# A change to a kernel

A Trainium2 kernel in raw Bass. Each change is traced through the code before it is run; then its result is given, and at the end why.

## The inputs

From the reference program:

~~~python
D_MODEL = 1024
BATCH = 1
SEQ = 256
DEPTH = 2
N_MIXERS = 2
N_CONV_LAYERS = (DEPTH + 1) // 2
N_ATTN_LAYERS = DEPTH // 2
D_FF = 2816
CONV_WIDTH = 3
HEAD_DIM = 64
N_HEADS = D_MODEL // HEAD_DIM
DILATION_GROUPS = ((128, 1), (512, 4), (2048, 16))
N_GROUPS = len(DILATION_GROUPS)
BLOCK = 128
N_BUCKETS = 32
MAX_EXACT = N_BUCKETS // 2
MAX_DISTANCE = 2048
RMS_EPS = 1e-6
NEG_INF = -1e30
DEPTH_2 = 1
RET_HEADS = 4
RET_DK = 128
RET_DV = D_MODEL // RET_HEADS
GDN_HEADS = 4
GDN_DK = 128
GDN_DV = D_MODEL // GDN_HEADS
CHUNK = 64
CONV_K = 4
N_GROUPS_2 = 4
EXPERTS_PER_GROUP = 4
TOP_K = 2
D_FF_EXPERT = 512
ROPE_BASE = 10000.0
NORM_EPS = 1e-6
L2_EPS = 1e-6
N_MOD = 6
RET_QK = RET_HEADS * RET_DK
RET_V = RET_HEADS * RET_DV
GDN_QK = GDN_HEADS * GDN_DK
GDN_V = GDN_HEADS * GDN_DV
IN_WIDTHS = (RET_QK, RET_QK, RET_V, RET_V, GDN_QK, GDN_QK, GDN_V, GDN_V, GDN_HEADS, GDN_HEADS, D_MODEL, D_MODEL)
D_IN = sum(IN_WIDTHS)
F32 = jnp.float32
_drawn_inputs = setup_inputs
def setup_inputs(seed=0):
    out = dict(first_inputs(seed))
    for name, value in second_inputs(seed + 1).items():
        if name != "x":
            out[name + "_2"] = value
    return out
def setup_inputs(seed=0):
    import zlib
    import numpy as np
    out = dict(_drawn_inputs(seed))
    spreads = {}
    factors = {'attn_q_gain': 7.848,
     'attn_k_gain': 7.566,
     'mod_b_2': 4.138,
     'norm_mix_w_2': 8.0,
     'gdn_a_log_2': 4.455,
     'gdn_dt_bias_2': 3.543,
     'gdn_norm_w_2': 8.0,
     'norm_ffn_w_2': 8.0,
     'b_group_2': 8.0,
     'b_router_2': 33.427}
    for name, (base, spread) in spreads.items():
        noise = np.random.default_rng([zlib.crc32(name.encode()), seed]).standard_normal(out[name].shape)
        drawn = base * np.exp(spread * noise) if base else spread * noise
        out[name] = jnp.asarray(drawn.astype(out[name].dtype))
    for name, factor in factors.items():
        out[name] = (out[name] * factor).astype(out[name].dtype)
    return out
~~~

## The kernel

This version passes the check below. Parts that the changes do not touch are left out, as marked.

~~~python
from contextlib import ExitStack
import numpy as np
import concourse.bass as bass
from concourse import mybir
F32 = mybir.dt.float32
F32R = mybir.dt.float32r
ALU = mybir.AluOpType
ACT = mybir.ActivationFunctionType
AX_X = mybir.AxisListType.X
P = 128
T = 256
TT = T // P
D = 1024
KT = D // P
D_FF = 2816
STEP_F = 256
N_FFN = D_FF // STEP_F
# ... lines 18 to 20 left out
HEADS, DH = 16, 64
ATT_G = 3
DILATION = ((128, 1), (512, 4), (2048, 16))
BUCKETS = 32
# ... lines 25 to 33 left out
U_CONV, U_ATT, U_MIX, U_OUT = 12, 36, 32, 4
U0 = {}
# ... lines 36 to 39 left out
    U0[_name] = _at
    _at += _n
COL = {}
# ... lines 43 to 45 left out
    COL[_name] = _at
# ... lines 47 to 49 left out
    COL[_name] = _at
    _at += _n
ROWS_B = _at - ROWS_A
N_COLS = _at
# ... lines 54 to 59 left out
BRIDGE_NORM, BRIDGE_TURN, BRIDGE_ATT = 12, 6, 12
LEVELS = 7
DIST = 384
def build(nc, a, out):
    with ExitStack() as ctx:
# ... lines 65 to 88 left out
        def S(name):
            name = COUNTER.get(name, name)
            if name not in sems:
                sems[name] = ctx.enter_context(nc.semaphore(name))
            return sems[name]
        def sb(name, shape, dt=F32, scope=ctx):
            return scope.enter_context(nc.sbuf_tensor(name, shape, dt))
        hi = [sb(f"hi{i}", [P, UNIT], F32R) for i in range(SPLIT)]
        lo = [sb(f"lo{i}", [P, UNIT], F32R) for i in range(SPLIT)]
        xT_hi = sb("xT_hi", [P, KT, T], F32R)
        xT_lo = sb("xT_lo", [P, KT, T], F32R)
# ... lines 100 to 107 left out
        val = w16[:, TT * D:2 * TT * D].rearrange("p (k t) -> p k t", k=KT)
        ps = ctx.enter_context(nc.psum_tensor("ps", [P, 8, 512], F32))
# ... lines 110 to 120 left out
        with ExitStack() as sc:
            FM = ffn_memory(sc, "ffn")
            rows_a, rows_b = sb("rows_a", [P, P], F32, sc), sb("rows_b", [P, P], F32, sc)
            zero = sb("zero", [P, D], F32, sc)
            onehot = sb("onehot", [BUCKETS, DIST], F32, sc)
            relb = sb("relb", [BUCKETS, ATT_G * HEADS], F32, sc)
            bmask = sb("bmask", [ATT_G * HEADS, DIST], F32, sc)
            bvec = sb("bvec", [ATT_G * HEADS, DIST], F32, sc)
            mod_raw = [sb(f"modraw{i}", [P, 4, 512], F32, sc) for i in range(2)]
            mod_part = sb("modpart", [P, 512], F32, sc)
            mod_acc = sb("modacc", [P, 4, 512], F32, sc)
# ... lines 132 to 138 left out
        with ExitStack() as sc:
            qT = sb("qT", [P, ATT_G, KT, T], F32, sc)
            kT = sb("kT", [P, ATT_G, KT, T], F32, sc)
            vt = sb("vt", [P, ATT_G, TT, D], F32, sc)
            with ExitStack() as s2:
                qnorm1 = sb("qnorm1", [P, TT, 512], F32, s2)
                hss = sb("hss", [P, TT * 8], F32, s2)
# ... lines 146 to 154 stand in the diff
                arec = sb("arec", [P, TT, HEADS], F32, s2)
        part = [w16[:, i * 1024:i * 1024 + 1024].rearrange("p (t n) -> p t n", t=TT) for i in range(4)]
        stage, sqr, qnorm = part[0:2], part[2], [part[3], qnorm1]
        att_o = xn
# ... lines 159 to 248 left out
        ident = sb("ident", [P, P])
        ones = sb("ones", [P, P])
        mirror = sb("mirror", [P, P])
        rw = sb("rw", [P, KT, 20])
        cols = sb("cols", [P, N_COLS])
        eps = sb("eps", [P, 1])
        root = sb("root", [P, 1])
# ... lines 256 to 272 left out
        def load_unit(sp, u, halves, it=None, per=0):
            if u >= RAW and raw_uses(u):
                last = raw_last(u)
                sp.wait_ge(S("lo_ready"), last + 1 if it is None else it * per + (last + 1))
# ... lines 277 to 281 left out
        def round_ahead(act, first, units=(0, 1)):
            for u in (first + i for i in units):
                round_unit(act, u)
                done.add(("a", u))
        def split_ahead(dve, first, units=(0, 1)):
            for u in (first + i for i in units):
                split_unit(dve, u)
                done.add(("s", u))
        def round_unit(act, u, it=None, per=0):
            if it is None and ("a", u) in done:
                return
            landed = 32 * (raw_uses(u) + 1)
            act.wait_ge(S(f"raw_loaded{raw_slot(u)}"), landed if it is None else it * (32 * per // RAW) + landed)
            if u >= SPLIT:
                act.wait_ge(S("pair_used"), u - SPLIT + 1 if it is None else it * per + (u - SPLIT + 1))
            nc.scalar.activation(hi[u % SPLIT][:, :], raw[raw_slot(u)][:, :], ACT.Copy).then_inc(S("hi_ready"), 1)
        def split_unit(dve, u, it=None, per=0):
            if it is None and ("s", u) in done:
                return
            dve.wait_ge(S("hi_ready"), u + 1 if it is None else it * per + (u + 1))
            nc.vector.tensor_tensor(lo[u % SPLIT][:, :], raw[raw_slot(u)][:, :], hi[u % SPLIT][:, :].bitcast(F32),
                                    ALU.subtract).then_inc(S("lo_ready"), 1)
        def pe_wait_unit(pe, u, it=None, per=0):
            pe.wait_ge(S("lo_ready"), u + 1 if it is None else it * per + (u + 1))
        def wait_used(eng, u, it=None, per=0):
            eng.wait_ge(S("pair_used"), u + 1 if it is None else it * per + (u + 1))
        def warm(n, bank):
            for _ in range(n):
                nc.tensor.matmul(ps[:, bank, 0:P], ones[:, :], ones[:, :], start=True, stop=True, skip_group_check=True)
# ... lines 311 to 314 left out
        def out_unit(pe, u, o_hi, o_lo, k0, first, last, it=None, per=0, between=None):
            pe_wait_unit(pe, u, it, per)
            w_hi = hi[u % SPLIT][:, :].rearrange("p (k n) -> p k n", k=2)
            w_lo = lo[u % SPLIT][:, :].rearrange("p (k n) -> p k n", k=2)
            order = [(k, t) for t in range(TT) for k in range(2)] if last else [(k, t) for k in range(2) for t in range(TT)]
            for step, (k, t) in enumerate(order):
                for n in range(2):
                    if between and (step, n) in between:
                        between[step, n]()
                    ts, ns = slice(t * P, t * P + P), slice(n * 512, n * 512 + 512)
                    last_mm = product(ps[:, ACC[2 * t + n], :], o_hi[:, k0 + k, ts], o_lo[:, k0 + k, ts],
                                      w_hi[:, k, ns], w_lo[:, k, ns], first and k == 0, last and k == 1)
# ... lines 327 to 339 stand in the diff
                               w_lo[:, k, :], kk == 0, kk == KT - 1)
                if by_tile and half == 0 and fresh:
                    if (t, k) == (0, 1):
                        turn_tile(pe, fresh, 1, 0)
                    if (t, k) == (1, 0):
                        turn_tile(pe, fresh, 0, 1)
                    if (t, k) == (1, 1):
                        turn_tile(pe, fresh, 1, 1)
            last.then_inc(S("pair_used"), 1)
        def feat_unit(pe, u, bank, turn=None):
# ... lines 350 to 352 left out
            for k in range(KT):
                wait_pair(pe, turn, k)
# ... lines 355 to 358 left out
            last.then_inc(S("pair_used"), 1)
# ... lines 360 to 368 left out
        def norm_sums_act(act, n):
            for t in range(TT):
                if n:
                    act.wait_ge(S("h_ready"), 4 * (n - 1) + 2 * t + 2)
                else:
                    act.wait_ge(S(f"x_loaded{t}"), 16)
                nc.scalar.activation(xn[:, t, :], h[:, t, :], ACT.Square, accum_out=ssq[:, t:t + 1]).then_inc(S("norm_sq"), 1)
        def norm_act(act, n):
            nc.scalar.activation(root[:, :], eps[:, :], ACT.Sqrt)
            for t in range(TT):
# ... lines 379 to 381 left out
                nc.scalar.activation(rms[:, t:t + 1], ssq[:, t:t + 1], ACT.Sqrt, bias=eps[:, 0:1], scale=1.0 / D).then_inc(S("norm_rms"), 1)
# ... lines 383 to 392 left out
        def turn_tile(pe, n, t, half):
# ... lines 394 to 396 left out
            else:
                pe.wait_ge(S(f"x_loaded{t}"), 16)
            if i == 3 or n == 0 and i == 2:
                pe.wait_ge(S("xT_ready"), XT_AT[TURN_OF[n]] + (4 if n == 0 and i == 3 else 2))
            for j in range(4):
                c = (4 * half + j) * P
# ... lines 403 to 409 stand in the diff
                    act.wait_ge(S("turned"), KT * TURN_OF[n] + 2 * i + pair + 1)
                    for j in (2 * pair, 2 * pair + 1):
                        k = 4 * half + j
# ... lines 413 to 420 stand in the diff
        def tile_dve(dve, n, half, t, gain):
            i, ts = TILE_PARTS.index((half, t)), slice(t * P, t * P + P)
            for pair in range(2):
                dve.wait_ge(S("turned_val"), KT * TURN_OF[n] + 2 * i + pair + 1)
# ... lines 425 to 432 left out
        def add_and_turn_dve(dve, n, last_unit, factor, gain, next_unit):
            split_ahead(dve, next_unit, (0,))
            add_tile(dve, last_unit, factor, 0)
            tile_dve(dve, n, 0, 0, gain)
            add_tile(dve, last_unit, factor, 1)
            tile_dve(dve, n, 0, 1, gain)
# ... lines 439 to 444 stand in the diff
        def turn_ahead(pe, n):
            return {(3, 0): lambda: turn_tile(pe, n, 0, 0)}
        TURN_BANK = {n: 0 if n in (5, 7) else 4 for n in (1, 5, 7, 8)}
        def turn_pe(pe, n, src, ready, counts):
            for t in range(TT):
                pe.wait_ge(S(ready), AT.get(ready, 0) + counts[t])
                for k in range(KT):
                    ins = nc.tensor.transpose(ps[:, TURN_BANK[n] + k // 2, (k % 2) * T + t * P:(k % 2) * T + t * P + P],
                                              src[:, t, k * P:k * P + P], ident[:, :])
                    if t == TT - 1:
                        ins.then_inc(S("turned"), 1)
        def turn_act(act, n, scale, shift):
            for k in range(KT):
                act.wait_ge(S("turned"), KT * n + 2 * (k // 2) + 2)
                src = ps[:, TURN_BANK[n] + k // 2, (k % 2) * T:(k % 2) * T + T]
                if scale is None:
                    ins = nc.scalar.activation(val[:, k, :], src, ACT.Copy)
                else:
# ... lines 463 to 470 stand in the diff
                nc.vector.tensor_tensor(xT_lo[:, k:k + 2, :], val[:, k:k + 2, :], xT_hi[:, k:k + 2, :].bitcast(F32),
                                        ALU.subtract).then_inc(S("xT_ready"), 1)
        def wait_pair(pe, n, k):
            if n is not None and k % 2 == 0:
                pe.wait_ge(S("xT_ready"), XT_AT[n] + k // 2 + 1)
# ... lines 476 to 491 left out
        def ffn_sp(sp, f, w_in, w_out, mod_src=None, mod_ring=None, mod_n=0):
# ... lines 493 to 510 left out
            def step(i, it):
# ... lines 512 to 515 left out
                if f.mod is not None and it is not None:
                    b = i - f.peel
                    sp.wait_ge(S(f"mod_free{b}"), it + mod_n * 4)
# ... lines 519 to 525 left out
        def ffn_act(act, f):
# ... lines 527 to 542 left out
            def inner_hi(j, it):
# ... lines 544 to 547 left out
                nc.scalar.activation(m["h_hi"][b][:, :, :].rearrange("p k t -> p (k t)"), ps[:, GU[b][0], :],
                                     ACT.Copy).then_inc(S("hid_hi"), 1)
            ffn_loop(act, f, step)
# ... lines 551 to 557 stand in the diff
                dve.wait_ge(S(f"mod_loaded{b}"), it * 32 + (mod_n * 128 + 32))
                for k in range(4):
                    kk = 4 * b + k
                    src = mod_ring[b][:, k, :]
                    if k:
                        dve.wait_ge(S("mod_sum"), it * 6 + (mod_n * 24 + 3 * b + k))
                    elif b:
                        dve.wait_ge(S("mod_free0"), it + (mod_n * 4 + 1))
                    if kk == 0:
                        ins = nc.vector.tensor_scalar(mod_part[:, :], src, cs[:, 0:1], None, ALU.mult)
                    else:
                        dst = mod_part[:, :] if kk < KT - 1 else mod_acc[:, bass.ds(it, 1), :].rearrange("p a n -> p (a n)")
                        ins = nc.vector.scalar_tensor_tensor(dst, src, cs[:, kk:kk + 1], mod_part[:, :], ALU.mult, ALU.add)
                    ins.then_inc(S("mod_sum" if k < 3 else f"mod_free{b}"), 1)
# ... lines 572 to 585 stand in the diff
                    dve.wait_ge(S("norm_rstd"), 2 * f.norm + 2)
                for t in range(TT):
# ... lines 588 to 604 left out
        def ffn_pe(pe, f, then=None, after_first=None):
# ... lines 606 to 632 left out
        def wait_acc(eng, last_unit, t):
            if t == 0:
                eng.wait_ge(S("acc_tile0"), LAST_OUT.index(last_unit) + 1)
            else:
                wait_used(eng, last_unit)
# ... lines 638 to 645 left out
        F0 = Ffn(U0["ffn0"], 0, N_FFN, FM, 0, mod=0)
        F1 = Ffn(U0["ffn1"], N_FFN, N_FFN, FM, 2, mod=1)
        F2 = Ffn(U0["ffn2"], 2 * N_FFN, N_FFN, FM, 3)
# ... lines 649 to 660 left out
        def mod_cols_dve(dve, n):
            dve.wait_ge(S("mod_turned"), n + 1)
            for v in range(2):
                b = COL["modb"] + MOD_PAIR[n][v] * KT
                nc.vector.tensor_tensor(modcol[:, 2 * n + v, :], ps[:, MOD_BANK[n], v * KT:v * KT + KT], cols[:, b:b + KT],
                                        ALU.add).then_inc(S("mod_cols"), 1)
            dve.wait_ge(S("mod_cols"), 2 * n + 2)
            b = COL[("nmix2", "nffn2")[n]]
            nc.vector.scalar_tensor_tensor(amix[:, n, :], modcol[:, 2 * n + 1, :], 1.0, cols[:, b:b + KT], ALU.add,
                                           ALU.mult).then_inc(S("mod_scale"), 1)
# ... lines 671 to 686 left out
        def gates_act(act):
            act.wait_ge(S("gate_sum"), 1)
            for c in range(4):
                nc.scalar.activation(gate_row[:, :, c * 256:c * 256 + 256], ps[:, ACC[c], :].rearrange("p (v n) -> p v n", v=2),
                                     ACT.Copy).then_inc(S("gate_row"), 1)
        def add_gated(dve, last_unit, v, tmp, n, banks=ACC):
# ... lines 693 to 700 left out
        def out_sp(sp, u0, w):
            src = w.rearrange("(k p) n -> p k n", p=P)
            for m in range(U_OUT):
                load_unit(sp, u0 + m, halves_k(u0 + m, src[:, 2 * m:2 * m + 2, :], 2))
        def out_act(act, u0):
            for m in range(U_OUT):
                round_unit(act, u0 + m)
# ... lines 708 to 717 stand in the diff
            for i in range(4):
                for part in range(3):
# ... lines 720 to 723 left out
        def conv_pe(pe, n):
# ... lines 725 to 730 left out
            for m in range(U_OUT):
                pe.wait_ge(S("conv_lo"), m + 1)
                out_unit(pe, U0["conv_out"] + m, y_hi, y_lo, 2 * m, m == 0, m == U_OUT - 1,
                         between=turn_ahead(pe, 2) if m == U_OUT - 1 else None)
        def conv_act(act):
            def copy(i):
# ... lines 737 to 739 left out
                nc.scalar.activation(c_sb[:, :, :].rearrange("p f t -> p (f t)"), ps[:, CB[i][1], :],
                                     ACT.Copy).then_inc(S("conv_c"), 1)
# ... lines 742 to 750 left out
        def conv_dve(dve):
            nc.vector.memset(vpad[:, :, 0:2], 0.0).then_inc(S("conv_pad"), 1)
            dve.wait_ge(S("conv_pad"), 1)
            def mix(i):
                wait_used(dve, U0["conv"] + 3 * i + 2)
                dve.wait_ge(S("conv_c"), i + 1)
                bank = ps[:, CB[i][2], :].rearrange("p (f t) -> p f t", f=2)
                nc.vector.tensor_tensor(vpad[:, :, 2:T + 2], c_sb[:, :, :], bank, ALU.mult).then_inc(S("conv_v"), 1)
# ... lines 759 to 771 left out
                bank = ps[:, CB[i][0], :].rearrange("p (f t) -> p f t", f=2)
                nc.vector.tensor_tensor(yval[:, :, :], cacc[:, :, :], bank, ALU.mult).then_inc(S("conv_y"), 1)
# ... lines 774 to 783 left out
            for m in range(U_OUT):
                split_unit(dve, U0["conv_out"] + m)
                if m == 1:
                    mix(3)
            add_and_turn_dve(dve, 2, U0["conv_out"] + 3, 1.0, cols[:, COL["ffn2"]:COL["ffn2"] + KT], U0["ffn1"])
# ... lines 789 to 795 stand in the diff
        def att_sp(sp):
            src = a["attn_w_qkv"].rearrange("o (k p) n -> p (o k) n", p=P)
            for ch in range(NCH):
# ... lines 799 to 802 left out
        def bias_pool(pool):
            pool.dma_start(onehot[:, :], a["onehot"]).then_inc(S("bias_in"), 16)
            pool.dma_start(relb[:, :], a["rel_bias"]).then_inc(S("bias_in"), 16)
            pool.dma_start(bmask[:, :], a["dist_mask"]).then_inc(S("bias_in"), 16)
            pool.dma_start(mirror[:, :], a["mirror"]).then_inc(S("mirror_in"), 16)
            pool.wait_ge(S("bias_masked"), 1)
# ... lines 809 to 824 stand in the diff
                src = bass.AP(bias_vec, hd * DIST, [[1, P], [HEADS * DIST, ATT_G], [1, T]])
                pool.dma_start(bt[hd % 2][:, :, :], src).then_inc(S(f"bias_tile{hd % 2}"), 16)
        def att_pe(pe, n):
            def turn(ch):
                q = qk_index(ch)
                pe.wait_ge(S("qk_norm"), q + 1)
                if q >= 2:
                    pe.wait_ge(S("qk_evac"), 2 * (q - 1))
                for pr in range(4):
                    for t in range(TT):
                        last = nc.tensor.transpose(ps[:, 4 + 2 * (q % 2) + pr // 2, (pr % 2) * T + t * P:(pr % 2) * T + t * P + P],
                                                   qnorm[q % 2][:, t, pr * P:pr * P + P],
# ... lines 837 to 856 stand in the diff
                    pe.wait_ge(S("att_rec"), 1)
                for g in range(ATT_G):
                    c = g * w
                    last = nc.tensor.matmul(ps[:, LOG[t] + c // 512, c % 512:c % 512 + w], qT[r:r + DH, g, pr, t * P:t * P + P],
                                            kT[r:r + DH, g, pr, 0:w], start=True, stop=True, skip_group_check=True)
                last.then_inc(S("att_score"), 1)
# ... lines 863 to 870 left out
            def values(s):
                hd, t = s // 2, s % 2
                pe.wait_ge(S(f"att_probT{t}"), hd + 1)
                if hd == 8 and t == 0:
                    pe.wait_ge(S("att_half"), 1)
                nb = t + 1
                for g in range(ATT_G):
                    for b in range(nb):
                        c = g * nb + b
                        last = nc.tensor.matmul(ps[:, O[t], (hd % 8) * DH:(hd % 8) * DH + DH], probT[t][:, c * P:c * P + P],
                                                vt[:, g, b, hd * DH:hd * DH + DH], start=(c == 0), stop=(c == ATT_G * nb - 1),
                                                skip_group_check=True)
                last.then_inc(S("att_value"), 1)
# ... lines 884 to 909 stand in the diff
                wait_used(act, u + 1)
                g, c = ch // 6, ch % 6
                q = qk_index(ch)
                if ch == 0:
                    act.wait_ge(S("norm_rstd"), 2 * n + 2)
                if is_qk(ch) and q >= 2:
                    act.wait_ge(S("qk_norm"), q - 1)
                for t in range(TT):
                    dst = stage[q % 2][:, t, :] if is_qk(ch) else vt[:, g, t, (c - 4) * 512:(c - 4) * 512 + 512]
                    nc.scalar.activation(dst, ps[:, 2 * (ch % 2) + t, :], ACT.Identity, scale=rstd[:, t:t + 1], bias=0.0).then_inc(S("qkv_copy"), 1)
                if is_qk(ch):
                    act.wait_ge(S("qkv_copy"), 2 * ch + 2)
                    if q:
                        act.wait_ge(S("qk_ss"), q)
                    nc.scalar.activation(sqr[:, :, :], stage[q % 2][:, :, :], ACT.Square).then_inc(S("qk_sq"), 1)
                    act.wait_ge(S("qk_ss"), q + 1)
                    nc.scalar.activation(hrms[:, :], hss[:, :], ACT.Sqrt, bias=eps[:, 0:1], scale=1.0 / DH).then_inc(S("qk_rms"), 1)
            for ch in range(NCH):
                round_unit(act, U0["att"] + 2 * ch)
# ... lines 929 to 935 stand in the diff
                act.wait_ge(S("att_nmax"), s + 1)
# ... lines 937 to 942 stand in the diff
                hd, t = s // 2, s % 2
                if s + 1 < 2 * HEADS:
                    exp(s + 1)
                if t == 0:
# ... lines 947 to 955 stand in the diff
                dve.wait_ge(S("qk_sq"), q + 1)
# ... lines 957 to 963 left out
                if q >= 2:
                    dve.wait_ge(S("qk_turned"), q - 1)
# ... lines 966 to 969 left out
            def evac(ch):
                g, c, q = ch // 6, ch % 6, qk_index(ch)
                dve.wait_ge(S("qk_turned"), q + 1)
                dst = qT if c < 2 else kT
                gain = COL["qgain" if c < 2 else "kgain"] + g
                for half in range(2):
                    k0 = 4 * (c % 2) + 2 * half
                    nc.vector.tensor_scalar(dst[:, g, k0:k0 + 2, :].rearrange("p k t -> p (k t)"), ps[:, 4 + 2 * (q % 2) + half, :],
                                            cols[:, gain:gain + 1], None, ALU.mult).then_inc(S("qk_evac"), 1)
# ... lines 979 to 986 left out
            def logits(s):
                hd, t = s // 2, s % 2
                w = P * (t + 1)
                dve.wait_ge(S("att_score"), s + 1)
# ... lines 991 to 997 stand in the diff
                dve.wait_ge(S("att_logit"), s + 1)
                nc.vector.tensor_scalar(namax[:, s % 4:s % 4 + 1], amax[:, s % 4:s % 4 + 1], -1.0, None, ALU.mult).then_inc(S("att_nmax"), 1)
            def half_out(hf):
# ... lines 1001 to 1012 stand in the diff
            logits(1)
            for s in range(2 * HEADS):
                if s - 1 in AHEAD:
                    split_ahead(dve, U0["att_out"], (AHEAD.index(s - 1),))
                if s + 2 < 2 * HEADS:
                    logits(s + 2)
                if s % 2:
# ... lines 1020 to 1031 stand in the diff
        def row(i, n=8):
            return sm[:, i, 0:n]
# ... lines 1034 to 1078 left out
        def const_wait(eng):
            eng.wait_ge(S("mix_const"), 144)
# ... lines 1081 to 1084 left out
        def chunk_half(pe, j, pair):
# ... lines 1086 to 1100 left out
            if pair == 1:
                last.then_inc(S("pair_used"), 1)
# ... lines 1103 to 1350 left out
        def mix_proj_act(act):
# ... lines 1352 to 1381 left out
            def post(c):
# ... lines 1383 to 1817 left out
        def merge(dve, hf):
            dve.wait_ge(S("sig_used"), 5 + hf)
# ... lines 1820 to 1822 left out
        def merged_lo_dve(dve, hf):
            for b in range(2):
                ks = slice(4 * hf + 2 * b, 4 * hf + 2 * b + 2)
                dve.wait_ge(S("mo_hi"), 2 * hf + b + 1)
                nc.vector.tensor_tensor(xT_lo[:, ks, :].rearrange("p k t -> p (k t)"), ps[:, 2 + b, :],
                                        xT_hi[:, ks, :].rearrange("p k t -> p (k t)").bitcast(F32), ALU.subtract).then_inc(S("mo_lo"), 1)
# ... lines 1829 to 1887 left out
                             (io4[:, :], a["iota4"])):
                pool.dma_start(dst, src).then_inc(S("router_const"), 16)
# ... lines 1890 to 1895 stand in the diff
            pool.wait_ge(S("h_ready"), 28)
            for dst, src in ((strict[:, :], a["strict"]), (slot_no[:, :], a["slot_no"]), (moe_cols[:, :], a["moe_cols"])):
# ... lines 1898 to 1951 left out
        def router_act(act):
            act.wait_ge(S("router_const"), 80)
            nc.scalar.activation(rw_hi[:, :, :], rw[:, :, :], ACT.Copy).then_inc(S("rw_hi"), 1)
        def moe_act(act):
            u0 = U0["moe"]
# ... lines 1957 to 1962 left out
            for t in range(TT):
                act.wait_ge(S("x_turned"), AT["x_turned"] + t + 1)
                for c in range(2):
                    nc.scalar.activation(xtok_hi[:, t, c * 512:c * 512 + 512], ps[:, 4 + 2 * t + c, :], ACT.Copy).then_inc(S("xtok_hi"), 1)
            round_unit(act, GUU[1])
            def gathered(m, f):
                if f % 2 == 0:
                    act.wait_ge(S("fill_hi_mm"), fill_no(m, f))
                    nc.scalar.activation(xg_hi(m)[:, f:f + 2, :].rearrange("p k s -> p (k s)"), ps[:, fill_bank(m, f), :],
                                         ACT.Copy).then_inc(S("fill_hi"), 1)
# ... lines 1973 to 1978 left out
            def inner_hi(b):
                act.wait_ge(S("e_turned"), b + 1)
                nc.scalar.activation(inner(e_hi, hid0_hi, b), ps[:, 6, :].rearrange("p (k s) -> p k s", k=4), ACT.Copy).then_inc(S("e_hi"), 1)
# ... lines 1982 to 2051 left out
        def moe_dve(dve):
            u0 = U0["moe"]
# ... lines 2054 to 2258 left out
        def moe_pe(pe):
# ... lines 2260 to 2308 left out
            def turn(b):
                pe.wait_ge(S("e_prod"), b + 1)
                if b:
                    pe.wait_ge(S("e_lo"), b)
                for k in range(4):
                    ins = nc.tensor.transpose(ps[:, 6, k * P:k * P + P], prod[b % 2][:, k * P:k * P + P], ident[:, :])
                ins.then_inc(S("e_turned"), 1)
            def down_unit(n, i):
# ... lines 2317 to 2324 left out
                for b, k in [(b, k) for b in blocks for k in range(2)] if i else [(b, k) for k in range(2) for b in blocks]:
                    f, o_hi, o_lo = 2 * i + k, inner(e_hi, hid0_hi, b), inner(e_lo, hid0_lo, b)
# ... lines 2327 to 2331 left out
                last.then_inc(S("pair_used"), 1)
            def first_down_unit(i):
# ... lines 2334 to 2354 left out
                last.then_inc(S("pair_used"), 1)
# ... lines 2356 to 2405 left out
            down_unit(LAST, 1)
            first_down_unit(1)
# ... lines 2408 to 2417 stand in the diff
            conv_sp(sp)
            ffn_sp(sp, F1, v1[0], v2[0], a["mod_w"], mod_raw, 1)
            ffn_sp(sp, F2, w1[1], w2[1])
# ... lines 2421 to 2430 left out
        def _(pool):
            nc.gpsimd.memset(eps[:, :], EPS).then_inc(S("eps_set"), 1)
# ... lines 2433 to 2437 left out
            mix_pool(pool)
# ... lines 2439 to 2446 stand in the diff
            norm_act(act, 1)
# ... lines 2448 to 2463 stand in the diff
            act.wait_ge(S("mod_scale"), 2)
            turn_act(act, 7, amix[:, 0, :], modcol[:, 0, :])
# ... lines 2466 to 2473 left out
        def _(dve):
            dve.wait_ge(S("tables_turned"), 2)
            nc.vector.tensor_copy(cols[:, 0:ROWS_A], ps[:, 2, 0:ROWS_A]).then_inc(S("cols_copied"), 1)
            nc.vector.tensor_copy(cols[:, ROWS_A:N_COLS], ps[:, 3, 0:ROWS_B]).then_inc(S("cols_copied"), 1)
            dve.wait_ge(S("cols_copied"), 2)
            g = cols[:, COL["qgain"]:COL["qgain"] + ATT_G]
            nc.vector.tensor_scalar(g, g, DH ** -0.5, None, ALU.mult).then_inc(S("cols_ready"), 2)
# ... lines 2481 to 2491 stand in the diff
            turn_dve(dve, 1)
            mod_cols_dve(dve, 0)
# ... lines 2494 to 2500 stand in the diff
            gates_dve(dve)
            split_ahead(dve, U0["mix"])
# ... lines 2503 to 2521 left out
        def _(pe):
# ... lines 2523 to 2525 left out
            nc.tensor.transpose(ps[:, 2, 0:ROWS_A], rows_a[0:ROWS_A, :], ident[0:ROWS_A, 0:ROWS_A]).then_inc(S("tables_turned"), 1)
            nc.tensor.transpose(ps[:, 3, 0:ROWS_B], rows_b[0:ROWS_B, :], ident[0:ROWS_B, 0:ROWS_B]).then_inc(S("tables_turned"), 1)
            def turn_norm(n, k, then=lambda: warm(BRIDGE_TURN, 3), bridge=BRIDGE_NORM):
                warm(bridge, 3)
                turn_pe(pe, k, xn, "norm_x", (X_AT[n] + 1, X_AT[n] + 2))
# ... lines 2531 to 2538 stand in the diff
            conv_pe(pe, 1)
            ffn_pe(pe, F1, turn_ahead(pe, 3))
            ffn_pe(pe, F2, turn_ahead(pe, 4), after_first=lambda eng: mod_cols_pe(eng, 1))
# ... lines 2542 to 2549 left out
def constants():
    f = np.float32
    dist = 255 - np.arange(DIST)
    onehot = np.zeros((BUCKETS, DIST), f)
# ... lines 2554 to 2559 left out
        onehot[b, x] = 1.0
# ... lines 2561 to 2563 left out
    half = DK // 2
# ... lines 2565 to 2608 left out
~~~

## The check

Each version is built for the chip and then run in the instruction-level simulator with its race detector on. The run must end, and the outputs must be finite and agree with the reference within bounds. A version can fail by a data race, a semaphore race, a deadlock, NaN or inf, wrong values, a read of memory that it has not written, or a refusal by the build. The simulator fills memory that was never written with NaN and refuses most reads of bytes that still belong to an earlier tile.

## Change 1, to the kernel above

~~~diff
--- before.py
+++ after.py
@@ -146,9 +146,9 @@
                 hrms = sb("hrms", [P, TT * 8], F32, s2)
                 hrstd = sb("hrstd", [P, TT * 8], F32, s2)
             with ExitStack() as s2:
-                bt = [sb(f"bt{i}", [P, ATT_G, T], F32, s2) for i in range(2)]
                 prob = [[sb(f"prob{t}{i}", [P, ATT_G * P * (t + 1)], F32, s2) for i in range(2)] for t in range(TT)]
                 probT = [sb("probT0", [P, ATT_G * P], F32, s2), sb("probT1", [P, ATT_G * T], F32, s2)]
+                bt = [sb(f"bt{i}", [P, ATT_G, T], F32, s2) for i in range(2)]
                 amax = sb("amax", [P, 2 * TT], F32, s2)
                 namax = sb("namax", [P, 2 * TT], F32, s2)
                 asum = sb("asum", [P, TT, HEADS], F32, s2)
@@ -327,13 +327,15 @@
                 if last and (k, t) == (1, 0):
                     last_mm.then_inc(S("acc_tile0"), 1)
             last_mm.then_inc(S("pair_used"), 1)
-        def tok_unit(pe, u, half, banks, fresh=None, it=None, per=0):
+        def tok_unit(pe, u, half, banks, fresh=None, it=None, per=0, between=None):
             pe_wait_unit(pe, u, it, per)
             w_hi = hi[u % SPLIT][:, :].rearrange("p (k n) -> p k n", k=4)
             w_lo = lo[u % SPLIT][:, :].rearrange("p (k n) -> p k n", k=4)
             by_tile = fresh is not None
             for t, k in [(t, k) for t in range(TT) for k in range(4)] if by_tile else [(t, k) for k in range(4) for t in range(TT)]:
                 kk, ts = 4 * half + k, slice(t * P, t * P + P)
+                if between and (t, k) == (0, 2):
+                    between()
                 if by_tile and k % 2 == 0:
                     wait_tile_pair(pe, fresh, t, kk // 2)
                 last = product(ps[:, banks[t], :], xT_hi[:, kk, ts], xT_lo[:, kk, ts], w_hi[:, k, :],
@@ -403,7 +405,7 @@
                 ins = nc.tensor.transpose(tile_block(n, i, j), h[:, t, c:c + P], ident[:, :])
                 if j % 2:
                     ins.then_inc(S("turned"), 1)
-        def tiles_act(act, n, gain):
+        def tiles_act(act, n, gain, next_unit, ahead):
             for i, (half, t) in enumerate(TILE_PARTS):
                 ts = slice(t * P, t * P + P)
                 for pair in range(2):
@@ -413,8 +415,7 @@
                         ins = nc.scalar.activation(xT_hi[:, k, ts], tile_block(n, i, j), ACT.Identity,
                                                    scale=gain[:, k:k + 1], bias=0.0)
                     ins.then_inc(S("turned_val"), 1)
-            if n == 0:
-                act.wait_ge(S("eps_set"), 1)
+            round_ahead(act, next_unit, ahead)
             norm_sums_act(act, n)
             act.wait_ge(S("norm_sq"), 2 * n + 2)
             nc.scalar.activation(rms[:, :], ssq[:, :], ACT.Sqrt, bias=eps[:, 0:1], scale=1.0 / D).then_inc(S("norm_rms"), 2)
@@ -439,6 +440,7 @@
             split_ahead(dve, next_unit, (1,))
             tile_dve(dve, n, 1, 0, gain)
             tile_dve(dve, n, 1, 1, gain)
+            split_ahead(dve, next_unit, (2,))
             rstd_dve(dve, n)
         def wait_tile_pair(pe, n, t, pair):
             pe.wait_ge(S("xT_ready"), XT_AT[TURN_OF[n]] + 4 * (pair // 2) + 2 * t + pair % 2 + 1)
@@ -463,8 +465,8 @@
                     ins = nc.scalar.activation(val[:, k, :], src, ACT.Identity, scale=scale[:, k:k + 1],
                                                bias=0.0 if shift is None else shift[:, k:k + 1])
                 ins.then_inc(S("turned_val"), 1)
-        def turn_dve(dve, n):
-            for k in range(0, KT, 2):
+        def turn_dve(dve, n, pairs=range(0, KT, 2)):
+            for k in pairs:
                 dve.wait_ge(S("turned_val"), KT * n + k + 2)
                 nc.vector.tensor_copy(xT_hi[:, k:k + 2, :], val[:, k:k + 2, :]).then_inc(S("xT_hi_ready"), 1)
                 dve.wait_ge(S("xT_hi_ready"), XT_HI_AT[n] + k // 2 + 1)
@@ -551,7 +553,7 @@
             gate(f.n - 1, None)
             round_unit(act, f.out(f.n - 1))
             inner_hi(f.n - 1, None)
-        def ffn_dve(dve, f, mod_ring=None, mod_part=None, mod_acc=None, mod_n=0, after_first=None):
+        def ffn_dve(dve, f, mod_ring=None, mod_part=None, mod_acc=None, mod_n=0, beside_second=None):
             m = f.mem
             def modulation(i, it):
                 b = i - f.peel
@@ -572,14 +574,14 @@
             def step(i, it):
                 split_unit(dve, f.ab(i), it, PER)
                 split_unit(dve, f.ab(i) + 1, it, PER)
+                if i == 1 and beside_second:
+                    beside_second(dve)
                 if i:
                     up(i - 1, it)
                     split_unit(dve, f.out(i - 1), it, PER)
                     inner_lo(i - 1, it)
                 if f.mod is not None and it is not None:
                     modulation(i, it)
-                if i == 0 and after_first:
-                    after_first(dve)
             def up(j, it):
                 b, J = j % 2, f.base + j
                 if j == 0:
@@ -708,10 +710,6 @@
         def out_dve(dve, u0):
             for m in range(U_OUT):
                 split_unit(dve, u0 + m)
-        def out_pe(pe, u0, o_hi, o_lo, turn, then):
-            for m in range(U_OUT):
-                wait_pair(pe, turn, 2 * m)
-                out_unit(pe, u0 + m, o_hi, o_lo, 2 * m, m == 0, m == U_OUT - 1, between=then if m == U_OUT - 1 else None)
         CB = [(0, 1, 2), (3, 4, 5), (6, 7, 0), (1, 2, 3)]
         def conv_sp(sp):
             src = a["conv_w_in"].rearrange("o (k p) n -> p (o k) n", p=P)
@@ -789,7 +787,8 @@
         NCH = 6 * ATT_G
         def is_qk(ch):
             return ch % 6 < 4
-        LOG0, SUM_AT = 2, ATT_G * P
+        SUM_AT = ATT_G * P
+        LOG, PT, O, SUM = {0: 6, 1: 4}, {0: 7, 1: 2}, {0: 0, 1: 1}, (6, 3)
         AHEAD = (10, 20)
         def qk_index(ch):
             return 4 * (ch // 6) + min(ch % 6, 4)
@@ -809,16 +808,14 @@
             pool.dma_start(bias_vec.ap(), bvec[:, :]).then_inc(S("bias_out"), 16)
         def bias_pe(pe):
             pe.wait_ge(S("bias_in"), 48)
-            pe.wait_ge(S("cols_copied"), 2)
-            nc.tensor.matmul(ps[0:ATT_G * HEADS, 2, 0:DIST], relb[:, :], onehot[:, :], start=True, stop=True).then_inc(S("bias_mm"), 1)
+            nc.tensor.matmul(ps[0:ATT_G * HEADS, 7, 0:DIST], relb[:, :], onehot[:, :], start=True, stop=True).then_inc(S("bias_mm"), 1)
         def bias_dve(dve):
             dve.wait_ge(S("bias_mm"), 1)
             dve.wait_ge(S("bias_in"), 48)
-            nc.vector.tensor_tensor(bvec[:, :], ps[0:ATT_G * HEADS, 2, 0:DIST], bmask[:, :], ALU.add).then_inc(S("bias_masked"), 1)
+            nc.vector.tensor_tensor(bvec[:, :], ps[0:ATT_G * HEADS, 7, 0:DIST], bmask[:, :], ALU.add).then_inc(S("bias_masked"), 1)
         def att_pool(pool):
             pool.wait_ge(S("bias_out"), 16)
-            pool.wait_ge(S("qk_turned"), 12)
-            pool.wait_ge(S("qk_evac"), 24)
+            pool.wait_ge(S("qk_turned"), 1)
             for hd in range(HEADS):
                 if hd >= 2:
                     pool.wait_ge(S("att_logit"), 2 * (hd - 1))
@@ -837,20 +834,14 @@
                                                    mirror[:, :] if ch % 6 < 2 else ident[:, :])
                 last.then_inc(S("qk_turned"), 1)
             pe.wait_ge(S("mirror_in"), 16)
-            for ch in range(NCH):
-                if ch >= 2:
-                    pe.wait_ge(S("qkv_copy"), 2 * (ch - 1))
-                for half in range(2):
-                    tok_unit(pe, U0["att"] + 2 * ch + half, half, (2 * (ch % 2), 2 * (ch % 2) + 1), None if ch else n)
-                if ch >= 2 and is_qk(ch - 2):
-                    turn(ch - 2)
-            pe.wait_ge(S("qkv_copy"), 2 * NCH)
-            warm(BRIDGE_ATT, 0)
-            pe.wait_ge(S("qk_evac"), 24)
-            LOG, PT, O = {0: LOG0, 1: 0}, {0: 5, 1: 3}, {0: 6, 1: 7}
+            def first_scores():
+                scores(0)
+                scores(1)
             def scores(s):
                 hd, t = s // 2, s % 2
                 r, pr, w = (hd % 2) * DH, hd // 2, P * (t + 1)
+                if s == 0:
+                    pe.wait_ge(S("qk_evac"), 24)
                 if s >= 2:
                     pe.wait_ge(S("att_logit"), s - 1)
                 if s == HEADS + 4:
@@ -884,26 +875,54 @@
             def sums(hf):
                 pe.wait_ge(S("att_logit"), HEADS + 3 if hf == 0 else 2 * HEADS)
                 for t in range(TT):
-                    last = nc.tensor.matmul(ps[:, LOG0, SUM_AT + t * 8:SUM_AT + t * 8 + 8], mirror[:, :], asum[:, t, hf * 8:hf * 8 + 8],
+                    last = nc.tensor.matmul(ps[:, SUM[hf], SUM_AT + t * 8:SUM_AT + t * 8 + 8], mirror[:, :], asum[:, t, hf * 8:hf * 8 + 8],
                                             start=True, stop=True, skip_group_check=True)
                 last.then_inc(S("att_sums"), 1)
-            scores(0)
-            scores(1)
-            warm(BRIDGE_ATT, 7)
+            for ch in range(NCH):
+                u, banks = U0["att"] + 2 * ch, (2 * (ch % 2), 2 * (ch % 2) + 1)
+                if ch >= 2:
+                    pe.wait_ge(S("qkv_copy"), 2 * (ch - 1))
+                tok_unit(pe, u, 0, banks, None if ch else n)
+                if ch >= 2 and is_qk(ch - 2):
+                    turn(ch - 2)
+                tok_unit(pe, u + 1, 1, banks, None if ch else n, between=first_scores if ch == NCH - 1 else None)
             for s in range(2 * HEADS):
-                if s + 2 < 2 * HEADS:
+                if s == 2 * HEADS - 1:
+                    half_turn_pe(pe, n + 1, 0)
+                if s + 2 < 2 * HEADS and s:
                     scores(s + 2)
+                if s == 1:
+                    pe.wait_ge(S("qkv_copy"), 2 * NCH)
                 turn_probs(s)
+                if s == 0:
+                    scores(2)
                 if s:
                     values(s - 1)
                 if s == HEADS:
                     sums(0)
             values(2 * HEADS - 1)
             sums(1)
-            warm(BRIDGE_TURN, 3)
-            turn_pe(pe, n + 1, att_o, "att_half", (2, 2))
-            warm(BRIDGE_TURN, 7)
-            out_pe(pe, U0["att_out"], xT_hi, xT_lo, n + 1, turn_ahead(pe, 5))
+            for m in range(U_OUT):
+                wait_pair(pe, n + 1, max(2 * m, 2))
+                out_unit(pe, U0["att_out"] + m, xT_hi, xT_lo, 2 * m, m == 0, m == U_OUT - 1,
+                         between=turn_ahead(pe, 5) if m == U_OUT - 1 else None)
+                if m == 0:
+                    half_turn_pe(pe, n + 1, 1)
+        def half_bank(k):
+            return (4, 5, 2, 3)[k // 2]
+        def half_turn_pe(pe, turn, hf):
+            if hf == 0:
+                pe.wait_ge(S("att_logit"), 2 * HEADS)
+            pe.wait_ge(S("att_half"), hf + 1)
+            for k in range(4 * hf, 4 * hf + 4):
+                for t in range(TT):
+                    ins = nc.tensor.transpose(ps[:, half_bank(k), (k % 2) * T + t * P:(k % 2) * T + t * P + P],
+                                              att_o[:, t, k * P:k * P + P], ident[:, :])
+                ins.then_inc(S("turned"), 1)
+        def half_turn_act(act, turn, hf):
+            for k in range(4 * hf, 4 * hf + 4):
+                act.wait_ge(S("turned"), KT * turn + 2 * (k // 2) + 2)
+                nc.scalar.activation(val[:, k, :], ps[:, half_bank(k), (k % 2) * T:(k % 2) * T + T], ACT.Copy).then_inc(S("turned_val"), 1)
         def att_act(act, n):
             def post(ch):
                 u = U0["att"] + 2 * ch
@@ -929,7 +948,6 @@
                 round_unit(act, U0["att"] + 2 * ch + 1)
                 if ch:
                     post(ch - 1)
-            post(NCH - 1)
             def exp(s):
                 hd, t = s // 2, s % 2
                 x = prob[t][hd % 2][:, :]
@@ -937,6 +955,7 @@
                 nc.scalar.activation(x, x, ACT.Exp, bias=namax[:, s % 4:s % 4 + 1],
                                      accum_out=asum[:, t, hd:hd + 1]).then_inc(S("att_exp"), 1)
             exp(0)
+            post(NCH - 1)
             for s in range(2 * HEADS):
                 if s in AHEAD:
                     round_ahead(act, U0["att_out"], (AHEAD.index(s),))
@@ -947,9 +966,11 @@
                     act.wait_ge(S("att_turned"), s + 1)
                     if hd:
                         act.wait_ge(S("att_value"), s - 1)
-                    nc.scalar.activation(probT[0][:, :], ps[:, 5, 0:ATT_G * P], ACT.Copy).then_inc(S("att_probT0"), 1)
-            turn_act(act, n + 1, None, None)
-            out_act(act, U0["att_out"])
+                    nc.scalar.activation(probT[0][:, :], ps[:, PT[0], 0:ATT_G * P], ACT.Copy).then_inc(S("att_probT0"), 1)
+            half_turn_act(act, n + 1, 0)
+            round_ahead(act, U0["att_out"], (2,))
+            half_turn_act(act, n + 1, 1)
+            round_unit(act, U0["att_out"] + 3)
         def att_dve(dve, n):
             def norm(ch):
                 q = qk_index(ch)
@@ -991,7 +1012,7 @@
                 dve.wait_ge(S(f"bias_tile{hd % 2}"), 16 * (hd // 2 + 1))
                 if s >= 4:
                     dve.wait_ge(S("att_turned"), s - 3)
-                src = ps[:, 0:2, :].rearrange("p b n -> p (b n)")[:, 0:ATT_G * T] if t else ps[:, 2, 0:ATT_G * P]
+                src = ps[:, LOG[1]:LOG[1] + 2, :].rearrange("p b n -> p (b n)")[:, 0:ATT_G * T] if t else ps[:, LOG[0], 0:ATT_G * P]
                 nc.vector.tensor_tensor_reduce(prob[t][hd % 2][:, :].rearrange("p (g w) -> p g w", g=ATT_G),
                                                src.rearrange("p (g w) -> p g w", g=ATT_G), bt[hd % 2][:, :, T - w:T],
                                                1.0, -3.0e38, ALU.add, ALU.max, amax[:, s % 4:s % 4 + 1]).then_inc(S("att_logit"), 1)
@@ -1001,12 +1022,12 @@
                 dve.wait_ge(S("att_value"), 16 * (hf + 1))
                 hs = slice(8 * hf, 8 * hf + 8)
                 dve.wait_ge(S("att_sums"), hf + 1)
-                bank = ps[:, LOG0, SUM_AT:SUM_AT + TT * 8].rearrange("p (t h) -> p t h", t=TT)
+                bank = ps[:, SUM[hf], SUM_AT:SUM_AT + TT * 8].rearrange("p (t h) -> p t h", t=TT)
                 nc.vector.reciprocal(arec[:, :, hs], bank).then_inc(S("att_rec"), 1)
                 dve.wait_ge(S("att_rec"), hf + 1)
                 for t in range(TT):
                     ins = nc.vector.tensor_tensor(att_o[:, t, hf * 512:hf * 512 + 512].rearrange("p (h d) -> p h d", d=DH),
-                                                  ps[:, 6 + t, :].rearrange("p (h d) -> p h d", d=DH),
+                                                  ps[:, O[t], :].rearrange("p (h d) -> p h d", d=DH),
                                                   arec[:, t, hs].rearrange("p (h o) -> p h o", o=1).to_broadcast([P, 8, DH]), ALU.mult)
                 ins.then_inc(S("att_half"), 1)
             logits(0)
@@ -1020,12 +1041,14 @@
                     dve.wait_ge(S("att_turned"), s + 1)
                     if s >= 3:
                         dve.wait_ge(S("att_value"), s - 1)
-                    nc.vector.tensor_copy(probT[1][:, :], ps[:, 3:5, :].rearrange("p b n -> p (b n)")[:, 0:ATT_G * T]).then_inc(S("att_probT1"), 1)
+                    nc.vector.tensor_copy(probT[1][:, :], ps[:, PT[1]:PT[1] + 2, :].rearrange("p b n -> p (b n)")[:, 0:ATT_G * T]).then_inc(S("att_probT1"), 1)
                 if s == HEADS:
                     half_out(0)
+            turn_dve(dve, n + 1, (0, 2))
             half_out(1)
-            turn_dve(dve, n + 1)
-            out_dve(dve, U0["att_out"])
+            split_ahead(dve, U0["att_out"], (2,))
+            turn_dve(dve, n + 1, (4, 6))
+            split_unit(dve, U0["att_out"] + 3)
             add_and_turn_dve(dve, 5, U0["att_out"] + 3, 1.0, cols[:, COL["ffn2"] + KT:COL["ffn2"] + 2 * KT], U0["ffn3"])
         (RSS, RRMS, RRSTD, QSS0, QSS1, QRMS0, QRMS1, QRSTD0, QRSTD1, BETA, ALOG, DTB, EA, GX, GABS, GEXP, DEN, REC, SFR,
          SQ, POLY, LNP, RELU, SP_, LD, GC, GL, EGC, GLD, EGL, BG, OSS, ORMS, ORSTD) = range(34)
@@ -1890,6 +1913,7 @@
         def zero_pool(pool):
             nc.gpsimd.memset(zero[:, :], 0.0).then_inc(S("zero_set"), 1)
             pool.wait_ge(S("zero_set"), 1)
+            pool.wait_ge(S("pair_used"), 6)
             for i in range(2 * TT):
                 pool.dma_start(moe_rows.ap()[i * P:i * P + P, :], zero[:, :]).then_inc(S("rows_zeroed"), 16)
         def moe_pool(pool):
@@ -2408,10 +2432,10 @@
         block = ctx.enter_context(nc.Block())
         @block.sync
         def _(sp):
-            for t in range(TT):
-                sp.dma_start(h[:, t, :], a["x"].rearrange("o (t p) d -> t p (o d)", p=P)[t]).then_inc(S(f"x_loaded{t}"), 16)
             for dst, src in ((ident[:, :], a["identity"]), (rows_a[0:ROWS_A, :], a["rows_a"]), (rows_b[0:ROWS_B, :], a["rows_b"])):
                 sp.dma_start(dst, src).then_inc(S("tables"), 16)
+            for t in range(TT):
+                sp.dma_start(h[:, t, :], a["x"].rearrange("o (t p) d -> t p (o d)", p=P)[t]).then_inc(S(f"x_loaded{t}"), 16)
             w1, w2 = a["ffn1_w_in"], a["ffn1_w_out"]
             v1, v2 = a["ffn2_w_in"], a["ffn2_w_out"]
             ffn_sp(sp, F0, w1[0], w2[0], a["mod_w"], mod_raw, 0)
@@ -2439,8 +2463,10 @@
             moe_pool(pool)
         @block.scalar
         def _(act):
+            act.wait_ge(S("eps_set"), 1)
+            nc.scalar.activation(root[:, :], eps[:, :], ACT.Copy)
             act.wait_ge(S("cols_ready"), 2)
-            tiles_act(act, 0, cols[:, COL["ffn1"]:COL["ffn1"] + KT])
+            tiles_act(act, 0, cols[:, COL["ffn1"]:COL["ffn1"] + KT], U0["ffn0"], (0, 1, 2))
             nc.scalar.activation(cs[:, :], cols[:, COL["c"]:COL["c"] + KT], ACT.Silu).then_inc(S("cs_ready"), 1)
             ffn_act(act, F0)
             round_ahead(act, U0["conv"])
@@ -2448,16 +2474,16 @@
             turn_act(act, 1, cols[:, COL["mix"]:COL["mix"] + KT], None)
             conv_act(act)
             round_ahead(act, U0["ffn1"])
-            tiles_act(act, 2, cols[:, COL["ffn2"]:COL["ffn2"] + KT])
+            tiles_act(act, 2, cols[:, COL["ffn2"]:COL["ffn2"] + KT], U0["ffn1"], (2,))
             ffn_act(act, F1)
             round_ahead(act, U0["ffn2"])
-            tiles_act(act, 3, cols[:, COL["ffn1"] + KT:COL["ffn1"] + 2 * KT])
+            tiles_act(act, 3, cols[:, COL["ffn1"] + KT:COL["ffn1"] + 2 * KT], U0["ffn2"], (2,))
             ffn_act(act, F2)
             round_ahead(act, U0["att"])
-            tiles_act(act, 4, cols[:, COL["mix"] + KT:COL["mix"] + 2 * KT])
+            tiles_act(act, 4, cols[:, COL["mix"] + KT:COL["mix"] + 2 * KT], U0["att"], (2,))
             att_act(act, 4)
             round_ahead(act, U0["ffn3"])
-            tiles_act(act, 5, cols[:, COL["ffn2"] + KT:COL["ffn2"] + 2 * KT])
+            tiles_act(act, 5, cols[:, COL["ffn2"] + KT:COL["ffn2"] + 2 * KT], U0["ffn3"], (2,))
             ffn_act(act, F3)
             round_ahead(act, U0["mix"])
             norm_act(act, 6)
@@ -2481,11 +2507,10 @@
             dve.wait_ge(S("cols_ready"), 2)
             for half, t in TILE_PARTS:
                 tile_dve(dve, 0, half, t, cols[:, COL["ffn1"]:COL["ffn1"] + KT])
-            bias_dve(dve)
-            split_ahead(dve, U0["ffn0"])
+            split_ahead(dve, U0["ffn0"], (0, 1, 2))
             rstd_dve(dve, 0)
             dve.wait_ge(S("cs_ready"), 1)
-            ffn_dve(dve, F0, mod_raw, mod_part, mod_acc, 0)
+            ffn_dve(dve, F0, mod_raw, mod_part, mod_acc, 0, beside_second=bias_dve)
             split_ahead(dve, U0["conv"])
             add_to_h(dve, F0.out(N_FFN - 1), 0.5)
             norm_dve(dve, 1)
@@ -2494,7 +2519,7 @@
             conv_dve(dve)
             ffn_dve(dve, F1, mod_raw, mod_part, mod_acc, 1)
             add_and_turn_dve(dve, 3, F1.out(N_FFN - 1), 0.5, cols[:, COL["ffn1"] + KT:COL["ffn1"] + 2 * KT], U0["ffn2"])
-            ffn_dve(dve, F2, after_first=lambda eng: mod_cols_dve(eng, 1))
+            ffn_dve(dve, F2, beside_second=lambda eng: mod_cols_dve(eng, 1))
             add_and_turn_dve(dve, 4, F2.out(N_FFN - 1), 0.5, cols[:, COL["mix"] + KT:COL["mix"] + 2 * KT], U0["att"])
             att_dve(dve, 4)
             ffn_dve(dve, F3, mod_raw3, mod_part3, mod_acc3, 2)
@@ -2531,8 +2556,7 @@
                 then()
             for half, t in TILE_PARTS:
                 turn_tile(pe, 0, t, half)
-            bias_pe(pe)
-            ffn_pe(pe, F0)
+            ffn_pe(pe, F0, after_first=bias_pe)
             pe.wait_ge(S("bias_out"), 16)
             pe.wait_ge(S("rows_zeroed"), 64)
             turn_norm(1, 1, then=lambda: mod_cols_pe(pe, 0))
~~~

### Trace

1. Hunks in order.
- `bt` is allocated after `prob` and `probT`, so the aliasing with `qnorm1`, `hss`, `hrms`, `hrstd` shifts.
- `tok_unit` gains `between`, called at (t,k)=(0,2).
- `tiles_act` loses its `eps_set` wait and rounds extra units. `add_and_turn_dve` splits unit 2 ahead.
- `turn_dve` takes a pair list. `ffn_dve` replaces `after_first` (end of step 0) by `beside_second` (step 1).
- `out_pe` is deleted. Attention PSUM banks become LOG 6 / 4-5, PT 7 / 2-3, O 0 / 1, SUM 6 / 3.
- The bias matmul moves from bank 2 to bank 7. `att_pool` waits `qk_turned` 1 in place of `qk_turned` 12 and `qk_evac` 24.
- `att_pe` puts `turn` between the halves, scores 0 and 1 inside unit 35, and turns the output in halves. ACT and DVE follow.
- `zero_pool` waits `pair_used` 6. SP loads the tables before `x`. ACT copies `eps` into `root` at the start. `bias_pe` and `bias_dve` move into F0.

2. Layout, in bytes per partition from the start of the inner scope. `qnorm1` is 0..4096, and the three small tensors end at 4288. The probs now occupy 0..1536, ..3072, ..6144, ..9216. `probT` ends at 13824, and `bt` is 13824..19968. Does the early `bt` DMA still hit `qnorm1`? No: 13824 > 4288, so the dropped waits for 12 turns and 24 evacuations guarded an overlap that is gone. The total size is unchanged.

3. Could `bt` hit memory of the FFN or bias phase? `qk_turned` 1 follows PE's `qk_norm` wait. That needs DVE's first norm, which waits `qk_sq` from ACT, so all three engines have finished F2. PE also waited `bias_out` 16 and `rows_zeroed` 64 before the conv, which covers the DMA readers of `bvec` and `zero`. Closed.

4. `prob[0][0]` now lies over `qnorm1`, and `prob[1][0]` over `hss` and its neighbours. `logits(0)` waits `att_score` 1, and `scores(0)` waits `qk_evac` 24. Twelve turned chunks with two evacuations each give 24, so PE has read `qnorm1` for the last time. ACT's read of `hss` precedes DVE's norm, and that precedes `qk_norm`. Closed.

5. First scores. The last q/k chunk is 15, with q=11 in banks 6,7; q=10 used 4,5. At ch=17 PE runs unit 34, `turn(15)`, then unit 35 into banks 2,3. At k=2 it waits `qk_evac` 24, then writes bank 6 (384 columns) and banks 4,5 (768 columns). The open accumulation in 2,3 shares no bank with them. Can the wait deadlock? Evacuation 15 needs `qk_turned` 12, already issued, and does not need unit 35 to be consumed. The DVE loop lines holding it are left out, but their inputs are all available.

6. ACT now runs `exp(0)` before `post(17)`. `exp(0)` needs `att_nmax` 1, from `logits(0)`, from `scores(0)`, which is inside unit 35 and does not depend on `post(17)`. `post(17)` then waits for unit 35. PE at s=0 does `turn_probs(0)` into bank 7, then `scores(2)` after `att_logit` 1. At s=1 it does `scores(3)`, then waits `qkv_copy` 36 before writing banks 2,3 and before `values(0)` in bank 0. That wait also covers `vt`. No cycle.

7. Middle trip, s=16. PE issues `scores(18)` to bank 6, turns, `values(15)`, then `sums(0)` to bank 6 columns 384..400 after `att_logit` 19. `logits(18)` has therefore read bank 6. `scores(20)` is held by `if s == HEADS + 4:`, followed by the `att_rec` 1 wait, so the reciprocal's read does not collide with it. `values(16)` waits `att_half` 1 before reusing bank 0.

8. Tail, s=31. `half_turn_pe(...,0)` waits `att_logit` 32, so banks 4,5 are read out, and `att_half` 1. It reads only columns 0..511 of `att_o`, while `half_out(1)` writes 512..1023. `turned` rises by 4 over base 40, and ACT waits 42 and 44. DVE's pairs 0 and 2 wait `turned_val` 42 and 44. `sums(1)` in bank 3 comes after `values(31)`, which waited for the last `probT1` copy out of banks 2,3. Closed.

9. Does output unit 0 overwrite the half-turn banks or get overwritten? ACC's definition is left out. `CB[3]` = (1,2,3), still read during conv_out, and the old turn in 0..3 beside the output units both fit ACC = 4..7. Output unit 0 waits `max(2 * m, 2)`, hence two `xT_ready` counts, so ACT has emptied both 4 and 5. The second half turn uses 2,3 after `att_half` 2, which covers the `SUM[1]` read. Units 2 and 3 wait pairs 3 and 4. The tile turn inside unit 3 follows all of those evacuations. The order on DVE is pairs 0,2; `half_out(1)`; unit 2; pairs 4,6. Nothing there waits for something later.

10. Extra unit ahead. ACT rounds u0+2 and DVE splits it at every matching call: ffn0, ffn1, ffn2, att, ffn3. Its slot needs an earlier `pair_used`, which PE reaches using only tiles ACT has already produced. Is unit 2 repeated in the FFN loop? `done` skips only with `it is None`. `modulation` takes b from `i - f.peel`, and `mod_n * 4` gives four iterations of two steps, so 8 of 11 steps are looped and 3 are outside. `peel` itself is left out. Three leading steps would make steps 1 and `beside_second` static; nothing printed contradicts that.

11. Bias in F0. PE writes bank 7 at `after_first`, whose call site is left out. The first output unit waits for its `lo_ready`, and DVE issues that split after `bias_dve` in step 1. VectorE is strict FIFO, so the bank 7 read precedes the split's increment. The dropped `cols_copied` wait protected bank 2, which this matmul no longer touches. F2's modulation columns get the same order.

12. `zero_pool` waiting `pair_used` 6 could deadlock if it stood before `bias_pool`, because PE would wait `bias_in` 48 before unit 5. The Pool call order is left out, so no failure follows. In the other order Pool needs only `bias_masked` 1, which PE and DVE deliver without anything later from Pool. One engine in order increments `pair_used`, so the threshold is unambiguous.

13. The ACT start waits `eps_set` 1, set by Pool at once, and `root` is scratch written by ACT. This replaces the removed wait. The SP reorder has separate semaphores for tables and each x tile. `out_pe` has no printed caller left.

14. No printed line gives a fault. The riskiest new access is output unit 0 over half-turn banks 4,5, closed by `wait_pair(pe, n + 1, max(2 * m, 2))`. Remaining doubt lies in the unseen `peel` and Pool order. The forecast is a pass.

Verdict before the run: it passes the check (chance of passing: 82 in 100).

### Result

The version passed the check. It also gave the right result on a Trainium2 chip.

## Why change 1 passed

A near version failed with a data race:

~~~text
PsumBankConflict: PSUM bank conflict (core 0): PE WRITE(ps) and the earlier Activation READ(ps) both use PSUM bank 5, partitions 0-31, and nothing orders them: the earlier instruction is Activation instruction #459 and engine PE is only synchronized with Activation instructions through #457.
Prior Instruction I-2695 : ACT Activation wait:S[turned]>=44 out=[dt.float32@w16_set+2816:[[4096, 128], [1, 256]]] in=[dt.float32@ps_set+2816:[[4096, 128], [1, 256]], 0, 1, 0] func=ActivationFunctionType.Copy  update:S[turned_val]++1
[cut]
~~~

From that version to this one:

~~~diff
--- before.py
+++ after.py
@@ -904,5 +904,5 @@
             sums(1)
             for m in range(U_OUT):
-                wait_pair(pe, n + 1, 2 * m)
+                wait_pair(pe, n + 1, max(2 * m, 2))
                 out_unit(pe, U0["att_out"] + m, xT_hi, xT_lo, 2 * m, m == 0, m == U_OUT - 1,
                          between=turn_ahead(pe, 5) if m == U_OUT - 1 else None)
~~~

The riskiest spot is output unit 0, which follows the first half turn with only the last probability turn, value and sum work between them. `half_bank` puts k = 0 and 1 in bank 4 and k = 2 and 3 in bank 5, and ACT copies them out in `half_turn_act`. `out_unit` then writes the `ACC` banks. The definition of `ACC` is left out, but the near message shows PE writing bank 5.

In the near version `wait_pair(pe, n + 1, 0)` asked for one `xT_ready` count. That count follows DVE's wait for `turned_val` 42, which means k = 0 and 1 were copied. The message names Activation #459 with `turned` >= 44, input at 2816 = 5 * 512 + 256 and output at 2816 = 2048 + 3 * 256: the k = 3 copy from bank 5. PE was synchronized only through #457, likely the k = 1 copy.

With `max(2 * m, 2)`, unit 0 asks for two counts. DVE gives the second after waiting `turned_val` 44, so k = 3 has left bank 5. Units 1, 2 and 3 wait as before, on k = 2, 4 and 6.

The rule is in the message and on the Trainium skill's PSUM page: two engines on one bank and quadrant must be ordered. A data wait for the first operands does that for the bank written only if it also covers that bank's evacuation. The near version on a chip: not run.

The trace in hindsight. The forecast was right. Step 9 decided it: "Output unit 0 waits `max(2 * m, 2)`, hence two `xT_ready` counts, so ACT has emptied both 4 and 5", the very line that the near version lacks. 

Step 9 inferred `ACC`, whose definition is left out, as 4..7; the message confirms bank 5 alone. Step 10 rested on the unseen `peel`, step 11 on the unseen call site of `after_first`, step 12 on the unseen Pool order, and step 5 on left-out DVE lines. The simulator pass settles that none of these gave a race or deadlock there; it does not show the values of those lines. The chip result was right as well.

To carry over. When a turn is split so that matmuls start after part of it, check that the first matmul waits for every evacuation of the PSUM banks it writes, as well as for the operands it reads.
